# A change to a kernel

A Trainium2 kernel in Tile. Each change is traced through the code before it is run; then its result is given, and at the end why.

## The inputs

From the reference program:

~~~python
D_MODEL = 1024
BATCH = 1
SEQ = 512
DEPTH = 2
GRID_W = 64
CTX_LEN = 256
N_MIXERS = 4
HEAD_DIM = 64
ATTN_SCALE = HEAD_DIM ** -0.5
ROPE_THETA = 10000.0
NORM_EPS = 1e-6
Q_BLOCK = 128
N_MOD = 6
DA_HEADS = D_MODEL // (2 * HEAD_DIM)
NA_HEADS = D_MODEL // HEAD_DIM
NA_ROWS_MAX = 8
NA_COLS = 16
LRU_WIDTH = D_MODEL
LRU_BLOCK = 256
LRU_BLOCKS = LRU_WIDTH // LRU_BLOCK
LRU_CONV = 4
LRU_C = 8.0
GQA_Q_HEADS = D_MODEL // HEAD_DIM
GQA_KV_HEADS = GQA_Q_HEADS // 4
D_FF = 4 * D_MODEL
N_MIXERS_2 = 2
N_ATT_LAYERS = (DEPTH + 1) // 2
N_SSM_LAYERS = DEPTH // 2
ATT_HEADS = 16
ATT_KV_HEADS = 4
ATT_GROUP = ATT_HEADS // ATT_KV_HEADS
ATT_DIM = ATT_HEADS * HEAD_DIM
ATT_IN_DIM = ATT_DIM + 2 * ATT_KV_HEADS * HEAD_DIM
WINDOW = 128
BLOCK = 128
SPAN = BLOCK + 2 * WINDOW
ROPE_BASE = 10000.0
ROPE_AXIS_DIM = HEAD_DIM // 2
SSM_D_INNER = 2 * D_MODEL
SSM_HEAD_DIM = 64
SSM_HEADS = SSM_D_INNER // SSM_HEAD_DIM
SSM_GROUPS = 4
SSM_GROUP_HEADS = SSM_HEADS // SSM_GROUPS
def setup_inputs(seed=0):
    out = dict(first_inputs(seed))
    for name, value in second_inputs(seed + 1).items():
        if name != "x":
            out[name + "_2"] = value
    return out
def setup_inputs(seed=0):
    import zlib
    import numpy as np
    out = dict(_drawn_inputs(seed))
    spreads = {}
    factors = {'norm1_g': 8.0,
     'norm2_g': 4.361,
     'a_q_norm_g': 8.0,
     'a_k_norm_g': 8.0,
     'a_lambda_q1': 8.0,
     'a_lambda_k1': 8.0,
     'a_lambda_q2': 8.0,
     'a_lambda_k2': 8.0,
     'a_subln_g': 8.0,
     'b_q_norm_g': 8.0,
     'b_k_norm_g': 8.0,
     'b_rpb': 54.398,
     'ctx_2': 6.304,
     'c_ctx_2': 3.811,
     'b_mod_2': 3.087,
     'att_sink_2': 8.0,
     'ssm_conv_b_2': 8.0,
     'ssm_d_2': 8.0,
     'ssm_norm_g_2': 33.51}
    for name, (base, spread) in spreads.items():
        noise = np.random.default_rng([zlib.crc32(name.encode()), seed]).standard_normal(out[name].shape)
        drawn = base * np.exp(spread * noise) if base else spread * noise
        out[name] = jnp.asarray(drawn.astype(out[name].dtype))
    for name, factor in factors.items():
        out[name] = (out[name] * factor).astype(out[name].dtype)
    return out
~~~

## The kernel

This version passes the check below. Parts that the changes do not touch are left out, as marked.

~~~python
import math
from contextlib import ExitStack
import numpy as np
import concourse.bass as bass
from concourse import mybir
from concourse.masks import make_identity
F32 = mybir.dt.float32
F32R = mybir.dt.float32r
AF = mybir.ActivationFunctionType
ALU = mybir.AluOpType
AX = mybir.AxisListType
PSUM = bass.MemoryType.PSUM
D = 1024
KC = 8
TL = 512
TC = 256
NEG = -1.0e30
LAT = (0, 0, TL)
LA = (0, 0, 256)
LB = (0, 256, 256)
CTX = (1, 0, TC)
# ... lines 22 to 33 left out
def _w2(w):
    k = w.shape[0] // 512
    return np.ascontiguousarray(w.reshape(k, 4, 128, 2, 2, 256).transpose(0, 3, 2, 4, 1, 5))
def _wmod(w):
    return np.ascontiguousarray(w.reshape(KC, 128, 24, 256).transpose(2, 1, 0, 3))
def _rope_da():
    t = np.arange(TL)
    row, col = (t % 8).astype(np.float32), (t // 8).astype(np.float32)
# ... lines 42 to 49 left out
def _rope_gqa():
    t = np.arange(TL)
    row, col = (t // 64).astype(np.float32), (t % 64).astype(np.float32)
# ... lines 53 to 61 left out
NA_LO = (0, 0, 1, 2)
NA_HI = (2, 3, 4, 4)
NA_W = tuple(128 * (b - a) for a, b in zip(NA_LO, NA_HI))
def _na_bias(rpb):
# ... lines 66 to 68 left out
    cs = np.clip(c - 8, 0, 48)
# ... lines 70 to 85 left out
def _tri():
    i = np.arange(128)
    f = (i[:, None] <= i[None, :]).astype(np.float32)
    return np.ascontiguousarray(np.stack([f, f.T], 1))
def _rep(v):
    v = np.asarray(v).reshape(1, -1)
    return np.ascontiguousarray(np.repeat(v, 128, axis=0))
def pack(i):
    i = {k: _np(v) for k, v in i.items()}
    o = {}
    x = i["x"][0].reshape(8, 64, D).transpose(1, 0, 2).reshape(TL, D)
# ... lines 97 to 99 left out
    o["cv"] = np.ascontiguousarray(np.stack(
# ... lines 101 to 106 left out
    o["w2"] = np.stack([_w2(w) for w in (*i["w_mlp2"], *i["ff_w2_2"])])
    u = []
    for w in (i["a_w_qkv"][0], i["b_w_qkv"][0]):
        w = w.reshape(D, 3, 8, 128)
        u += [_wB(w[:, :, h].reshape(D, 384)) for h in range(8)]
# ... lines 112 to 118 left out
    o["subg"] = np.ascontiguousarray(i["a_subln_g"][0].reshape(128, 1))
    c, s = _rope_da()
    c2, s2 = _rope_gqa()
    o["rope"] = np.ascontiguousarray(np.stack([c, s, c2, s2], 1))
    o["nab"] = _na_bias(i["b_rpb"][0])
    o["gmask"] = _gqa_mask()
    o["sink"] = _rep(i["att_sink_2"][0])
    w = i["ssm_w_in_2"][0]
    z, xs, b, c = w[:, :2048], w[:, 2048:4096], w[:, 4096:4608], w[:, 4608:5120]
    cols = []
    for g in range(4):
        cols += [xs[:, 512 * g:512 * g + 512], b[:, 128 * g:128 * g + 128], c[:, 128 * g:128 * g + 128],
                 z[:, 512 * g:512 * g + 512]]
    o["ws"] = _wA(np.concatenate(cols, 1))
    o["wdt"] = np.ascontiguousarray(w[:, 5120:].reshape(KC, 128, 64).transpose(1, 0, 2))
    cw = np.concatenate([i["ssm_conv_w_2"][0], i["ssm_conv_b_2"]], 0)
    cw = _vec(cw, 24)
    order = [j for g in range(4) for j in (4 * g, 4 * g + 1, 4 * g + 2, 4 * g + 3, 16 + g, 20 + g)]
    o["conv"] = np.ascontiguousarray(cw[:, :, order].transpose(0, 2, 1))
    o["dtb"] = np.ascontiguousarray(i["ssm_dt_bias_2"][0].reshape(64, 1))
# ... lines 139 to 145 stand in the diff
    def __init__(self, tc, I, out, es):
        self.tc, self.nc, self.I, self.out = tc, tc.nc, I, out
        self.es = es
        pool = lambda name, bufs, **k: es.enter_context(tc.tile_pool(name=name, bufs=bufs, **k))
        self.cp = pool("const", 1)
        self.wp = pool("w", 1)
        self.xp = pool("x", KC)
        self.ap = pool("a", 2 * KC)
        self.np_ = pool("n", 1)
        self.sm = pool("small", 6)
        self.mm = pool("mm", 2, space=PSUM)
        self.tp = pool("tp", 2, space=PSUM)
        self.dram = pool("dram", 1, space=bass.MemoryType.DRAM)
        self.k = 0
        self.modT = {}
        self.modq = []
        self.turn = 0
    def nm(self, s="t"):
        self.k += 1
        return f"{s}{self.k}"
    def scope(self, name, bufs, **k):
        return self.tc.tile_pool(name=name, bufs=bufs, reuse_waits="tile", **k)
    def load(self, pool, key, shape=None, ap=None, eng=None):
        src = self.I[key] if ap is None else ap
        shape = list(src.shape) if shape is None else shape
        t = pool.tile(shape, F32, name=self.nm(key), tag=self.nm(key))
        (eng or self.nc.scalar).dma_start(t, src)
        return t
    def small(self, n=1, tag="sm"):
        return self.sm.tile([128, n], F32, name=self.nm("sm"), tag=f"{tag}{n}")
    def consts(self):
# ... lines 177 to 179 left out
        self.ident = cp.tile([128, 128], F32, name="ident")
        make_identity(nc, self.ident)
        self.ones = cp.tile([128, 128], F32, name="ones")
        nc.gpsimd.memset(self.ones, 1.0 / 1024.0)
        self.eps6 = cp.tile([128, 1], F32, name="eps6")
        nc.gpsimd.memset(self.eps6, 1e-6)
        self.eps5 = cp.tile([128, 1], F32, name="eps5")
        nc.gpsimd.memset(self.eps5, 1e-5)
        self.cv = self.load(cp, "cv")
        self.bmod = self.load(cp, "bmod")
        self.ng = self.load(cp, "ng")
        self.lng = self.load(cp, "lng")
# ... lines 192 to 196 left out
    def sigmoid(self, out, x, tmp):
        nc = self.nc
        nc.gpsimd.tensor_scalar(tmp, x, -80.0, None, op0=ALU.max)
        nc.scalar.activation(tmp, tmp, AF.Exp, scale=-1.0)
        nc.scalar.activation(tmp, tmp, AF.Ln, bias=1.0)
        nc.scalar.activation(out, tmp, AF.Exp, scale=-1.0)
    def mod_start(self, l):
        self.modT[l] = self.cp.tile([128, 48, 2], F32, name=f"modT{l}")
    def mod_piece(self, l, c):
        nc = self.nc
        with self.tc.high_priority():
            raw = self.wp.tile([128, KC, 256], F32, name=self.nm("wmod"), tag="wr", bufs=2)
# ... lines 209 to 215 left out
            row = self.np_.tile([128, 256], F32, name=self.nm("mrow"), tag="mrow", bufs=1)
            nc.scalar.copy(row, ps)
            pt = self.tp.tile([128, 256], F32, name=self.nm("mpt"), tag="tp")
# ... lines 219 to 229 left out
    def wload(self, src):
        nc = self.nc
        _, two, a, b = src.shape
        raw = self.wp.tile([128, two, a, b], F32, name=self.nm("wr"), tag="wr", bufs=2)
        nc.sync.dma_start(raw, src)
        r = []
        for s in range(two):
            hi = self.wp.tile([128, a, b], F32R, name=self.nm("wh"), tag="wh", bufs=4)
            lo = self.wp.tile([128, a, b], F32R, name=self.nm("wl"), tag="wl", bufs=4)
            nc.scalar.copy(hi, raw[:, s])
            nc.vector.tensor_sub(lo, raw[:, s], hi)
            r.append((hi, lo))
        self.pump()
        return r
    def mm3(self, ps, lh, ll, rh, rl, first, last):
        mm = self.nc.tensor.matmul
        mm(ps, lh, rh, start=first, stop=False)
        mm(ps, lh, rl, start=False, stop=False)
        mm(ps, ll, rh, start=False, stop=last)
# ... lines 249 to 251 left out
    def xtile(self, s):
        pool, n = (self.xp, TL) if s == 0 else (self.cxp, TC)
        return pool.tile([128, n], F32, name=self.nm("x"), tag=f"x{s}", bufs=KC)
# ... lines 255 to 266 left out
    def ntile(self, n):
        return self.np_.tile([128, n], F32, name=self.nm("n"), tag="n", bufs=4)
    def bcast(self, ap, n, last):
        return ap.unsqueeze(2).to_broadcast([128, n, last])
    def colsum(self, x, r, square):
        nc = self.nc
        _, o, n = r
        c = slice(o, o + n)
        acc = self.np_.tile([128, n], F32, name=self.nm("acc"), tag="acc", bufs=2)
# ... lines 276 to 287 left out
        ps = self.tp.tile([128, 512], F32, name=self.nm("nps"), tag="tp")
# ... lines 289 to 292 left out
        rs = self.np_.tile([128, n], F32, name=self.nm("rs"), tag="rs", bufs=2)
        nc.scalar.activation(rs, ps, AF.Ln, bias=eps)
        nc.scalar.activation(rs, rs, AF.Exp, scale=-0.5)
# ... lines 296 to 300 left out
        A = self.sm.tile([128, KC], F32, name=self.nm("A"), tag="A", bufs=6)
        nc.vector.scalar_tensor_tensor(A, self.mod(l, 3 * which + 1, s), 1.0, self.ng[:, l, which], op0=ALU.add, op1=ALU.mult)
        sh = self.mod(l, 3 * which, s)
        rs = self.rstd(self.colsum(x, r, True), n, self.eps6)
# ... lines 305 to 309 left out
    def gemm(self, pool, piece, a, r, nk, sub, cols):
        _, o, n = r
        t = slice(o, o + n)
        ps = pool.tile([128, 512], F32, name=self.nm("ps"), tag="mm")
        hi, lo = piece[sub]
        for k in range(nk):
            self.mm3(ps[:, :n], hi[:, k, cols], lo[:, k, cols], a[k][0][:, t], a[k][1][:, t], k == 0, k == nk - 1)
        return ps[:, :n]
    def add_gated(self, x, m, r, ps, g):
        c = slice(r[1], r[1] + r[2])
        self.nc.vector.scalar_tensor_tensor(x[r[0]][m][:, c], ps, g[:, m:m + 1], x[r[0]][m][:, c], op0=ALU.mult, op1=ALU.add)
    def mlp(self, l, x, a, head, tail, done=None):
# ... lines 322 to 324 left out
        H = slice(0, 128)
# ... lines 326 to 339 left out
                            h[s][k] = (hp.tile([128, w], F32R, name=self.nm("hh"), tag=f"hh{s}", bufs=8),
                                       hp.tile([128, w], F32R, name=self.nm("hl"), tag=f"hl{s}", bufs=8))
# ... lines 342 to 370 left out
        H = slice(0, 128)
# ... lines 372 to 391 left out
        nc.scalar.activation(y, y, AF.Exp, scale=-0.5)
# ... lines 393 to 397 left out
    def qkv_tile(self, pieces, a, i, c0=0):
        s, tok = (0, slice(i * 128, i * 128 + 128)) if i < 4 else (1, slice((i - 4) * 128, (i - 4) * 128 + 128))
        ps = self.mm.tile([128, 384], F32, name=self.nm("qkv"), tag="mm")
# ... lines 401 to 408 left out
        nb = len(pairs)
        for b0 in range(0, nb, 2):
            bs = range(b0, min(b0 + 2, nb))
            pt = self.tp.tile([128, len(bs), 2, 128], F32, name=self.nm("pt"), tag="tp")
# ... lines 413 to 421 left out
        mm = self.nc.tensor.matmul
        mm(out, q[0][rows, qc], k[0][rows, kc], start=True, stop=False)
        mm(out, q[0][rows, qc], k[1][rows, kc], start=False, stop=False)
        mm(out, q[1][rows, qc], k[0][rows, kc], start=False, stop=True)
# ... lines 426 to 455 left out
                    raw = p.tile([128, 2, 4, 64], F32, name=self.nm("raw"), tag="raw", bufs=2)
                    xc = p.tile([128, 2, 4, 64], F32, name=self.nm("xc"), tag="xc", bufs=2)
# ... lines 458 to 489 left out
                            S = sp.tile([128, 1024], F32, name=self.nm("S"), tag="s")
# ... lines 491 to 505 left out
                            pt = self.tp.tile([128, per, 128], F32, name=self.nm("pt"), tag="tp")
# ... lines 507 to 520 left out
                    pt = self.tp.tile([128, ng * 128], F32, name=self.nm("pt"), tag="tp")
# ... lines 522 to 529 left out
        nt = nk // 128
        S = S[:, 512 - w:768]
# ... lines 532 to 541 left out
        nc.scalar.activation(e, e if w else S, AF.Exp, bias=mx, accum_out=sums[:, 0:1])
# ... lines 543 to 550 left out
            pt = self.tp.tile([128, t1 - t0, 128], F32, name=self.nm("pt"), tag="tp")
# ... lines 552 to 557 left out
    def neighbourhood(self, a, o):
        nc, tc = self.nc, self.tc
        with self.scope("na", 1) as p, self.scope("nas", 2, space=PSUM) as sp:
# ... lines 561 to 568 left out
            for u in range(8):
# ... lines 570 to 575 left out
                    raw = p.tile([128, 2, nh, 64], F32, name=self.nm("raw"), tag="raw", bufs=2)
                    xc = p.tile([128, 2, nh, 64], F32, name=self.nm("xc"), tag="xc", bufs=2)
# ... lines 578 to 593 left out
                for qt in range(4):
# ... lines 595 to 599 left out
                    for m in range(2):
                        rows = slice(64 * m, 64 * m + 64)
                        S = sp.tile([128, 1024], F32, name=self.nm("S"), tag="s")
# ... lines 603 to 608 left out
    def gqa(self, a, o):
        nc, tc = self.nc, self.tc
        with self.scope("ga", 1) as p, self.scope("gas", 2, space=PSUM) as sp:
# ... lines 612 to 615 left out
            for g in range(4):
                pieces = [self.wload(self.I["wqkv"][16 + g, kh]) for kh in range(2)]
                V = p.tile([128, 6, 64], F32, name=self.nm("V"), tag="V", bufs=2)
                R = [[p.tile([128, 512], F32R, name=self.nm("R"), tag="r", bufs=5) for _ in range(2)] for _ in range(2)]
                A = [[p.tile([128, 768], F32R, name=self.nm("A"), tag="t", bufs=4) for _ in range(2)] for _ in range(2)]
                K = [p.tile([128, 768], F32R, name=self.nm("K"), tag="k", bufs=3) for _ in range(2)]
                for i0 in (0, 2, 4):
                    raw = p.tile([128, 2, 6, 64], F32, name=self.nm("raw"), tag="raw", bufs=2)
# ... lines 624 to 630 left out
                    if i0 < 4:
                        xc = p.tile([128, 2, 6, 64], F32, name=self.nm("xc"), tag="xc", bufs=1)
# ... lines 633 to 648 left out
                for qt in range(6):
                    q = slice(128 * qt, 128 * qt + 128)
                    lo, hi = (max(qt - 1, 0), min(qt + 2, 4)) if qt < 4 else (0, 0)
                    w = 128 * (hi - lo)
                    for pr in range(2):
                        pv = self.tp.tile([128, 128], F32, name=self.nm("pv"), tag="tp")
                        for hh in range(2):
                            rows = slice(64 * hh, 64 * hh + 64)
                            S = sp.tile([128, 1024], F32, name=self.nm("S"), tag="s")
# ... lines 658 to 660 left out
                            vs = [V[:, j] for j in [*range(lo, hi), 4, 5]]
                            h = 4 * g + 2 * pr + hh
                            self.soft_pv(p, S, w, self.gmask(mask, qt, w), sink[:, h:h + 1], vs, pv, hh)
                        s, c = (0, q) if qt < 4 else (1, slice(128 * (qt - 4), 128 * (qt - 4) + 128))
                        nc.scalar.copy(ots[s][pr][:, c], pv)
# ... lines 666 to 670 left out
    def layer_norm(self, x, r, l, which, a=None, ml=None, part=None, scale=None):
        nc = self.nc
        s, o, n = r
        c = slice(o, o + n)
        g, b = self.lng[:, l, 2 * which], self.lng[:, l, 2 * which + 1]
        col = lambda t, k: t[:, k:k + 1]
        if a is not None:
            Ag, Bs = (self.sm.tile([128, KC], F32, name=self.nm("A"), tag="A", bufs=6) for _ in range(2))
            sc, sh = self.mod(ml, part + 1, s), self.mod(ml, part, s)
            nc.vector.scalar_tensor_tensor(Ag, sc, 1.0, g, op0=ALU.add, op1=ALU.mult)
            nc.vector.scalar_tensor_tensor(Bs, sc, 1.0, b, op0=ALU.add, op1=ALU.mult)
            nc.vector.tensor_add(Bs, Bs, sh)
        if scale is not None:
            g2, b2 = (self.sm.tile([128, KC], F32, name=self.nm("A"), tag="A", bufs=6) for _ in range(2))
            nc.vector.tensor_scalar(g2, g, scale, None, op0=ALU.mult)
            nc.vector.tensor_scalar(b2, b, scale, None, op0=ALU.mult)
# ... lines 687 to 690 left out
        rs = self.rstd(self.colsum(x, r, True), n, self.eps5)
        for kc in range(KC):
            xk = x[kc][:, c]
            nc.vector.tensor_mul(xk, xk, rs)
            if a is not None:
                t = self.ntile(n)
                nc.scalar.activation(t, xk, AF.Identity, scale=col(Ag, kc), bias=col(Bs, kc))
                self.split(t, a[kc][0][:, c], a[kc][1][:, c])
        for kc in range(KC):
            xk = x[kc][:, c]
            (nc.vector if a is None else nc.gpsimd).tensor_scalar(xk, xk, col(g, kc), col(b, kc), op0=ALU.mult, op1=ALU.add)
    def mod2(self, x, a, r, l, part):
        nc = self.nc
        s, o, n = r
        c = slice(o, o + n)
        A = self.sm.tile([128, KC], F32, name=self.nm("A"), tag="A", bufs=6)
        nc.vector.tensor_scalar(A, self.mod(l, part + 1, s), 1.0, None, op0=ALU.add)
        sh = self.mod(l, part, s)
        for kc in range(KC):
# ... lines 710 to 784 stand in the diff
        w = self.conv[:, ci]
        nc.vector.tensor_scalar(out, raw[:, 0:n], w[:, 0:1], w[:, 5:6], op0=ALU.mult, op1=ALU.add)
        for j in range(1, 5):
            nc.vector.scalar_tensor_tensor(out, raw[:, j:j + n], w[:, j:j + 1], out, op0=ALU.mult, op1=ALU.add)
        t = self.ntile(n)
        self.sigmoid(t, out, t)
        nc.gpsimd.tensor_mul(out, out, t)
# ... lines 792 to 798 stand in the diff
        v = lambda t: t.rearrange("p (h d) -> p h d", h=8)
        self.S0 = self.dram.tile([4, 128, 2, 512], F32, name="S0")
        with self.scope("sc", 1) as p, self.scope("scp", 4, space=PSUM) as yp:
            for g in range(4):
                f = []
                for k in range(3):
# ... lines 805 to 812 stand in the diff
                Bt = p.tile([128, 2, 128], F32, name=self.nm("Bt"), tag="Bt", bufs=2)
                for i in range(2):
                    nc.tensor.transpose(pb[:, i], f[4][:, 128 * i:128 * i + 128], self.ident)
                nc.scalar.copy(Bt, pb)
                st = {}
                for i in range(2):
                    pt = self.tp.tile([128, 512], F32, name=self.nm("pt"), tag="tp")
                    for j in range(4):
                        nc.tensor.transpose(pt[:, 128 * j:128 * j + 128], f[j][:, 128 * i:128 * i + 128], self.ident)
                    for d in range(2):
                        xd = p.tile([128, 512], F32, name=self.nm("xd"), tag="xd", bufs=3)
                        nc.vector.tensor_mul(v(xd), v(pt), self.bcast(self.dtd[:, 4 + i, 32 * d + 8 * g:32 * d + 8 * g + 8], 8, 64))
                        ps = yp.tile([128, 512], F32, name=self.nm("st"), tag="y")
                        nc.tensor.matmul(ps, Bt[:, i], xd, start=True, stop=True)
                        st[i, d] = ps
                S = p.tile([128, 2, 512], F32, name=self.nm("S"), tag="S", bufs=2)
                for d, (i0, i1) in enumerate(((0, 1), (1, 0))):
                    t = p.tile([128, 512], F32, name=self.nm("s0"), tag="s0", bufs=2)
# ... lines 831 to 962 stand in the diff
    with ExitStack() as es:
        P = Prog(tc, I, out, es)
        P.consts()
        def dump(x):
            for s in x:
                for kc, t in enumerate(x[s]):
                    nc.sync.dma_start(dbg[:, kc, TL * s:TL * s + (TL, TC)[s]], t)
        cs = ExitStack()
        P.cxp = cs.enter_context(tc.tile_pool(name="cx", bufs=KC, side="right"))
        P.cap = cs.enter_context(tc.tile_pool(name="ca", bufs=2 * KC, side="right"))
        for l in range(4):
            P.mod_start(l)
        R3 = (LA, LB, CTX)
        def load_x(s, key):
            x = []
            for kc in range(KC):
                t = P.xtile(s)
                nc.scalar.dma_start(t, I[key][:, kc])
                x.append(t)
            return x
        def spill(x, s):
            d = P.dram.tile([128, KC, (TL, TC)[s]], F32, name=P.nm("spill"), tag=P.nm("spill"))
            for kc in range(KC):
                nc.sync.dma_start(d[:, kc], x[kc])
            def back():
                y = []
                for kc in range(KC):
                    t = P.xtile(s)
                    nc.sync.dma_start(t, d[:, kc])
                    y.append(t)
                return y
            return back
        def ops(*ss):
            return {s: P.operands(s) for s in ss}
        x = {0: load_x(0, "x"), 1: load_x(1, "ctx")}
        for c in (0, 4, 1, 5, 2, 6, 3, 7):
            P.mod_piece(0, c)
        P.modq = [(l, c) for l in range(4) for c in range(24) if l or c >= 8]
        a = ops(0, 1)
        for r in R3:
            P.rms_mod(x[r[0]], a[r[0]], r, 0, 0)
        o = {0: [], 1: []}
        P.diff_attention(a, o)
        a = {s: P.split_all(o[s], s) for s in o}
        x = {0: load_x(0, "x"), 1: load_x(1, "ctx")}
        a2 = {}
        def norm_after(l, which):
            def f(r):
                if r[0] not in a2:
# ... lines 1012 to 1019 left out
        a, a2 = a2, {}
# ... lines 1021 to 1025 left out
        a, a2 = a2, {}
        back = spill(x[0], 0)
        o = {0: []}
        P.neighbourhood(a, o)
        a = {0: P.split_all(o[0], 0)}
        x = {0: back()}
        P.out_proj(1, 1, x, a, (LA, LB), norm_after(1, 1))
        if stop == "xa1":
            dump(x)
            cs.close()
            return
        a, a2 = a2, {}
        ctx2 = load_x(1, "ctx2")
        P.mlp(1, x, a, (LA, LB), (LA, LB))
        for kc in range(KC):
            t = P.ntile(TL)
            nc.scalar.copy(t.rearrange("p (r c) -> p r c", r=8), x[0][kc].rearrange("p (c r) -> p r c", r=8))
            nc.vector.tensor_copy(x[0][kc], t)
        if stop == "l1":
            dump(x)
            cs.close()
# ... lines 1047 to 1049 left out
        for r in (CTX, LA, LB):
            P.mod2(x[r[0]], a[r[0]], r, 2, 0)
        back = {s: spill(x[s], s) for s in x}
        o = {0: [], 1: []}
        P.gqa(a, o)
        a = {s: P.split_all(o[s], s) for s in o}
        x = {s: back[s]() for s in back}
        for s in x:
            for t in x[s]:
                nc.gpsimd.tensor_scalar(t, t, ALPHA, None, op0=ALU.mult)
        def ln_after(l, which, ml, part, scale):
            def f(r):
                if r[0] not in a2:
                    a2[r[0]] = P.operands(r[0])
                P.layer_norm(x[r[0]], r, l, which, a2[r[0]], ml, part, scale)
            return f
        P.out_proj(2, 2, x, a, R3, ln_after(0, 0, 2, 3, ALPHA))
        if stop == "ha0":
            dump(x)
            cs.close()
            return
        a, a2 = a2, {}
        P.mlp(2, x, a, R3, (CTX, LA, LB), ln_after(0, 1, 3, 0, ALPHA))
        if stop == "h0":
            dump(x)
            cs.close()
# ... lines 1076 to 1089 stand in the diff
        a, a2 = a2, {}
        def last(r):
            P.layer_norm(x[0], r, 1, 1)
            for kc in range(KC):
                nc.sync.dma_start(out[:, kc, r[1]:r[1] + r[2]], x[0][kc][:, r[1]:r[1] + r[2]])
        P.mlp(3, x, a, (LA, LB), (LA, LB), last)
def kernel(**inputs):
    import concourse.bacc as _bacc
    import concourse.tile as _tile
    from concourse.bass_utils import run_bass_kernel_spmd as _run
    nc = _bacc.Bacc("TRN2", target_bir_lowering=False, num_devices=1)
    arrays = pack(inputs)
    I = {n: nc.dram_tensor(n, v.shape, F32, kind="ExternalInput").ap() for n, v in arrays.items()}
    out = nc.dram_tensor("out", (128, KC, TL), F32, kind="ExternalOutput").ap()
    with _tile.TileContext(nc) as tc:
        build(tc, I, out)
    r = _run(nc, [arrays], core_ids=[0])
    y = np.asarray(r.results[0]["out"])
    return np.ascontiguousarray(y.transpose(2, 1, 0).reshape(1, TL, D))
~~~

## The check

Each version is built for the chip and then run in the instruction-level simulator with its race detector on. The run must end, and the outputs must be finite and agree with the reference within bounds. A version can fail by a data race, a semaphore race, a deadlock, NaN or inf, wrong values, a read of memory that it has not written, or a refusal by the build. The simulator fills memory that was never written with NaN and refuses most reads of bytes that still belong to an earlier tile. Tile gives a tile its slot at its first write; tiles of one tag take their slots in the order in which the code first writes them, while other ready work may be reordered; a deadlock over slots is found when the kernel is built. The race detector takes semaphore waits and drains, with what follows from them, as order. Queue order serves between TensorE's matmuls and transposes, except in the row-tile case below; on another engine it does not order a compute instruction's write after an earlier compute instruction's read, whatever the distance. It also counts as data races, when nothing orders them, two engines on one PSUM bank and 32-partition quadrant, reads included; two matmuls from different row tiles of one tiling mode into one bank and quadrant; and two Pool instructions in which different Q7 cores both read or both write the same 16 partitions, the cores being counted from each operand's start partition. A wait on an engine's compute instruction covers its earlier compute instructions. Most reads of SBUF or PSUM bytes last written under another tensor's name are refused, padding included.

## Change 1, to the kernel above

~~~diff
--- before.py
+++ after.py
@@ -139,7 +139,8 @@
     o["alog"] = _rep(i["ssm_a_log_2"][0])
     o["dskip"] = _vec(np.repeat(i["ssm_d_2"][0], 64), 16)
     o["sng"] = _vec(i["ssm_norm_g_2"][0], 16)
-    o["wso"] = _w2(i["ssm_w_out_2"][0])
+    o["wso"] = np.ascontiguousarray(
+        i["ssm_w_out_2"][0].reshape(2, 2, 4, 128, 4, 256).transpose(4, 0, 3, 1, 2, 5))
     o["tri"] = _tri()
     return o
 class Prog:
@@ -710,75 +711,86 @@
             t = self.ntile(n)
             nc.scalar.activation(t, x[kc][:, c], AF.Identity, scale=A[:, kc:kc + 1], bias=sh[:, kc:kc + 1])
             self.split(t, a[kc][0][:, c], a[kc][1][:, c])
-    def ssm_dt(self, p, a):
+    def ssm_consts(self, p, q):
         nc = self.nc
         big = lambda name: p.tile([128, 6, 64], F32, name=name)
-        self.DT, self.Acs, self.dtd, self.eTot = big("DT"), big("Acs"), big("dtd"), big("eTot")
+        self.dtd, self.eTot, self.nb = big("dtd"), big("eTot"), p.tile([128, 4, 64], F32, name="nb")
         self.tri = self.load(p, "tri")
         self.conv = self.load(p, "conv")
         self.dsk = self.load(p, "dskip")
         self.sng = self.load(p, "sng")
-        with self.scope("dt", 1) as q:
-            raw = self.load(q, "wdt")
-            dtb = self.load(q, "dtb")
-            an = self.load(q, "alog")
-            hi = q.tile([128, KC, 64], F32R, name="dth")
-            lo = q.tile([128, KC, 64], F32R, name="dtl")
-            nc.scalar.copy(hi, raw)
-            nc.vector.tensor_sub(lo, raw, hi)
-            one = q.tile([128, 128], F32, name="one")
-            nc.gpsimd.memset(one, 1.0)
-            nc.scalar.activation(an, an, AF.Exp)
-            dtT = q.tile([64, 768], F32, name="dtT")
-            for s, o, n in ((0, 0, TL), (1, TL, TC)):
-                ps = self.mm.tile([128, 512], F32, name=self.nm("ps"), tag="mm")
-                for k in range(KC):
-                    self.mm3(ps[:64, :n], hi[:, k], lo[:, k], a[s][k][0], a[s][k][1], k == 0, k == KC - 1)
-                nc.scalar.activation(dtT[:, o:o + n], ps[:64, :n], AF.Identity, bias=dtb)
-            pt = self.tp.tile([128, 6, 64], F32, name=self.nm("pt"), tag="tp")
-            for i in range(6):
-                nc.tensor.transpose(pt[:, i], dtT[:, 128 * i:128 * i + 128], self.ident[:64, :64])
-            t, e, u, v = (q.tile([128, 6, 64], F32, name=f"sp{k}") for k in range(4))
-            nc.vector.tensor_copy(t, pt)
-            nc.scalar.activation(e, t, AF.Abs)
-            nc.scalar.activation(e, e, AF.Exp, scale=-1.0)
-            nc.vector.tensor_scalar(u, e, 2.0, None, op0=ALU.add)
-            nc.vector.reciprocal(u, u)
-            nc.vector.tensor_mul(e, e, u)
-            nc.vector.tensor_mul(u, e, e)
-            nc.vector.tensor_scalar(v, u, 1.0 / 17.0, None, op0=ALU.mult)
-            for k in (15, 13, 11, 9, 7, 5, 3):
-                nc.vector.scalar_tensor_tensor(v, v, 1.0 / k, u, op0=ALU.add, op1=ALU.mult)
-            nc.vector.scalar_tensor_tensor(v, v, 1.0, e, op0=ALU.add, op1=ALU.mult)
-            nc.vector.tensor_scalar(t, t, 0.0, None, op0=ALU.max)
-            nc.vector.scalar_tensor_tensor(self.DT, v, 2.0, t, op0=ALU.mult, op1=ALU.add)
-            A = t
-            nc.vector.scalar_tensor_tensor(A, self.DT, -1.0, an.unsqueeze(1).to_broadcast([128, 6, 64]), op0=ALU.mult, op1=ALU.mult)
-            pa = self.tp.tile([128, 6, 64], F32, name=self.nm("pa"), tag="tp")
-            pt = self.tp.tile([128, 6, 64], F32, name=self.nm("pt"), tag="tp")
-            for i in range(6):
-                for d in range(2):
-                    c = slice(32 * d, 32 * d + 32)
-                    nc.tensor.matmul(pa[:, i, c], self.tri[:, d], A[:, i, c], start=True, stop=True)
-                nc.tensor.matmul(pt[:, i], one, A[:, i], start=True, stop=True)
-            nc.scalar.copy(self.Acs, pa)
-            nc.scalar.activation(self.eTot, pt, AF.Exp)
-            nc.vector.tensor_sub(v, pt, self.Acs)
-            nc.scalar.activation(v, v, AF.Exp)
-            nc.vector.tensor_mul(self.dtd, v, self.DT)
-            pr = self.tp.tile([64, 512], F32, name=self.nm("pr"), tag="tp")
-            for i in range(4):
-                for d in range(2):
-                    nc.tensor.matmul(pr[32 * d:32 * d + 32, 128 * i:128 * i + 128], A[:, i, 32 * d:32 * d + 32], self.tri[:, d],
-                                     start=True, stop=True, tile_position=(0, 32 * d))
-            rw = q.tile([64, 2, 512], F32, name="rw")
-            nc.scalar.copy(rw[:, 0], pr)
-            nc.scalar.activation(rw[:, 1], pr, AF.Exp)
-            self.rows = self.dram.tile([64, 2, 512], F32, name="rows")
-            nc.sync.dma_start(self.rows, rw)
+        raw = self.load(q, "wdt")
+        self.dtb = self.load(q, "dtb")
+        self.an = self.load(q, "alog")
+        hi = q.tile([128, KC, 64], F32R, name="dth")
+        lo = q.tile([128, KC, 64], F32R, name="dtl")
+        nc.scalar.copy(hi, raw)
+        nc.vector.tensor_sub(lo, raw, hi)
+        self.wdt = (hi, lo)
+        self.one = q.tile([128, 128], F32, name="one")
+        nc.gpsimd.memset(self.one, 1.0)
+        nc.scalar.activation(self.an, self.an, AF.Exp)
+        self.rows = self.dram.tile([2, 32, 2, 512], F32, name="rows")
+    def ssm_dt(self, q, a, s):
+        nc = self.nc
+        i0, nt = ((0, 4), (4, 2))[s]
+        n = 128 * nt
+        ts = slice(i0, i0 + nt)
+        hi, lo = self.wdt
+        dtT = q.tile([64, n], F32, name=self.nm("dtT"), tag="dtT", bufs=1)
+        ps = self.mm.tile([128, 512], F32, name=self.nm("ps"), tag="mm")
+        for k in range(KC):
+            self.mm3(ps[:64, :n], hi[:, k], lo[:, k], a[k][0], a[k][1], k == 0, k == KC - 1)
+        nc.scalar.activation(dtT, ps[:64, :n], AF.Identity, bias=self.dtb)
+        pt = self.tp.tile([128, nt, 64], F32, name=self.nm("pt"), tag="tp")
+        for i in range(nt):
+            nc.tensor.transpose(pt[:, i], dtT[:, 128 * i:128 * i + 128], self.ident[:64, :64])
+        t, e, u, v, dt, acs = (q.tile([128, nt, 64], F32, name=self.nm("sp"), tag=f"sp{k}", bufs=1) for k in range(6))
+        nc.vector.tensor_copy(t, pt)
+        nc.scalar.activation(e, t, AF.Abs)
+        nc.scalar.activation(e, e, AF.Exp, scale=-1.0)
+        nc.vector.tensor_scalar(u, e, 2.0, None, op0=ALU.add)
+        nc.vector.reciprocal(u, u)
+        nc.vector.tensor_mul(e, e, u)
+        nc.vector.tensor_mul(u, e, e)
+        nc.vector.tensor_scalar(v, u, 1.0 / 17.0, None, op0=ALU.mult)
+        for k in (15, 13, 11, 9, 7, 5, 3):
+            nc.vector.scalar_tensor_tensor(v, v, 1.0 / k, u, op0=ALU.add, op1=ALU.mult)
+        nc.vector.scalar_tensor_tensor(v, v, 1.0, e, op0=ALU.add, op1=ALU.mult)
+        nc.vector.tensor_scalar(t, t, 0.0, None, op0=ALU.max)
+        nc.vector.scalar_tensor_tensor(dt, v, 2.0, t, op0=ALU.mult, op1=ALU.add)
+        A = t
+        nc.vector.scalar_tensor_tensor(A, dt, -1.0, self.an.unsqueeze(1).to_broadcast([128, nt, 64]), op0=ALU.mult, op1=ALU.mult)
+        pa = self.tp.tile([128, nt, 64], F32, name=self.nm("pa"), tag="tp")
+        pt = self.tp.tile([128, nt, 64], F32, name=self.nm("pt"), tag="tp")
+        for i in range(nt):
+            for d in range(2):
+                c = slice(32 * d, 32 * d + 32)
+                nc.tensor.matmul(pa[:, i, c], self.tri[:, d], A[:, i, c], start=True, stop=True)
+            nc.tensor.matmul(pt[:, i], self.one, A[:, i], start=True, stop=True)
+        nc.scalar.copy(acs, pa)
+        nc.scalar.activation(self.eTot[:, ts], pt, AF.Exp)
+        nc.vector.tensor_sub(v, pt, acs)
+        nc.scalar.activation(v, v, AF.Exp)
+        nc.vector.tensor_mul(self.dtd[:, ts], v, dt)
+        if s:
+            return
+        nc.vector.tensor_scalar(dt, dt, 1.2e-38, None, op0=ALU.max)
+        nc.scalar.activation(dt, dt, AF.Ln)
+        nc.vector.tensor_sub(self.nb, dt, acs)
+        pr = self.tp.tile([64, 512], F32, name=self.nm("pr"), tag="tp")
+        for i in range(4):
+            for d in range(2):
+                nc.tensor.matmul(pr[32 * d:32 * d + 32, 128 * i:128 * i + 128], A[:, i, 32 * d:32 * d + 32], self.tri[:, d],
+                                 start=True, stop=True, tile_position=(0, 32 * d))
+        rw = q.tile([64, 2, 512], F32, name="rw")
+        nc.scalar.copy(rw[:, 0], pr)
+        nc.scalar.activation(rw[:, 1], pr, AF.Exp)
+        for d in range(2):
+            nc.sync.dma_start(self.rows[:, :, d].rearrange("k h t -> h k t"), rw[32 * d:32 * d + 32])
     def conv_silu(self, pool, out, ps, n, ci):
         nc = self.nc
-        raw = pool.tile([128, 516], F32, name=self.nm("raw"), tag="craw", bufs=1)
+        raw = pool.tile([128, n + 4], F32, name=self.nm("raw"), tag="craw", bufs=2)
         nc.gpsimd.memset(raw[:, 0:2], 0.0)
         nc.gpsimd.memset(raw[:, n + 2:n + 4], 0.0)
         nc.scalar.copy(raw[:, 2:n + 2], ps)
@@ -792,7 +804,7 @@
     def state(self, out, prev, e, ps):
         nc = self.nc
         v = lambda t: t.rearrange("p (h d) -> p h d", h=8)
-        nc.vector.tensor_mul(v(out), v(prev), self.bcast(e, 8, 64))
+        nc.gpsimd.tensor_mul(v(out), v(prev), self.bcast(e, 8, 64))
         nc.vector.tensor_add(out, out, ps)
     def ssm_ctx(self, a):
         nc = self.nc
@@ -805,8 +817,8 @@
                     src = self.I["ws"][5 * g + k]
                     piece = self.wload(src if k < 2 else src[:, 0:1])
                     for j in range(2 if k < 2 else 1):
-                        ps = self.gemm(self.mm, piece, a[1], CTX, KC, j, slice(0, 128))
-                        t = p.tile([128, TC], F32, name=self.nm("xc"), tag="xc", bufs=7)
+                        ps = self.gemm(self.mm, piece, a, CTX, KC, j, slice(0, 128))
+                        t = p.tile([128, TC], F32, name=self.nm("xc"), tag="xc", bufs=10)
                         self.conv_silu(p, t, ps, TC, 6 * g + 2 * k + j)
                         f.append(t)
                 pb = self.tp.tile([128, 2, 128], F32, name=self.nm("pb"), tag="tp")
@@ -831,132 +843,146 @@
                     nc.scalar.copy(t, st[i0, d])
                     self.state(S[:, d], t, self.eTot[:, 4 + i1, 32 * d + 8 * g:32 * d + 8 * g + 8], st[i1, d])
                 nc.sync.dma_start(self.S0[g], S)
-    def ssm_lat(self, a, x, l):
+    def ssm_front(self, p, a, g):
+        nc = self.nc
+        H = slice(0, 128)
+        y = p.tile([128, 4, TL], F32, name=self.nm("y"), tag="y", bufs=2)
+        f = [y[:, j] for j in range(4)] + [p.tile([128, TL], F32, name=self.nm("bc"), tag="bc", bufs=4) for _ in range(2)]
+        for k in (2, 0, 1):
+            piece = self.wload(self.I["ws"][5 * g + k])
+            for j in range(2):
+                ps = self.gemm(self.mm, piece, a, LAT, KC, j, H)
+                self.conv_silu(p, f[2 * k + j], ps, TL, 6 * g + 2 * k + j)
+        zs = []
+        for k in range(2):
+            piece = self.wload(self.I["ws"][5 * g + 3 + k])
+            for j in range(2):
+                ps = self.gemm(self.mm, piece, a, LAT, KC, j, H)
+                z, t = p.tile([128, TL], F32, name=self.nm("z"), tag="z", bufs=6), self.ntile(TL)
+                nc.scalar.copy(z, ps)
+                self.sigmoid(t, z, t)
+                nc.gpsimd.tensor_mul(z, z, t)
+                zs.append(z)
+        return y, f[4], f[5], zs
+    def ssm_scan(self, p, yp, g, y, BT, CT, zs):
         nc = self.nc
         v = lambda t: t.rearrange("p (h d) -> p h d", h=8)
+        Bt = p.tile([128, 4, 128], F32, name=self.nm("Bt"), tag="Bt", bufs=1)
+        G = p.tile([128, 2, 4, 128], F32, name=self.nm("G"), tag="G", bufs=1)
+        pb = self.tp.tile([128, 4, 128], F32, name=self.nm("pb"), tag="tp")
+        pg = yp.tile([128, 4, 128], F32, name=self.nm("pg"), tag="y")
+        for i in range(4):
+            c = slice(128 * i, 128 * i + 128)
+            nc.tensor.transpose(pb[:, i], BT[:, c], self.ident)
+            nc.tensor.matmul(pg[:, i], BT[:, c], CT[:, c], start=True, stop=True)
+        nc.scalar.copy(Bt, pb)
+        for d in range(2):
+            nc.vector.tensor_mul(G[:, d], pg, self.tri[:, d].unsqueeze(1).to_broadcast([128, 4, 128]))
+        xt = p.tile([128, 4, 512], F32, name=self.nm("xt"), tag="xt", bufs=1)
+        for i in range(4):
+            pt = self.tp.tile([128, 512], F32, name=self.nm("pt"), tag="tp")
+            for j in range(4):
+                nc.tensor.transpose(pt[:, 128 * j:128 * j + 128], y[:, j, 128 * i:128 * i + 128], self.ident)
+            nc.scalar.copy(xt[:, i], pt)
+        S = {}
+        order = ((0, 1, 2, 3), (3, 2, 1, 0))
+        hs = lambda d: slice(32 * d + 8 * g, 32 * d + 8 * g + 8)
+        for d in range(2):
+            S[d, order[d][0]] = s = self.xtile(0)
+            nc.sync.dma_start(s, self.S0[g, :, d])
+        for k in range(3):
+            for d in range(2):
+                i = order[d][k]
+                xd = p.tile([128, 512], F32, name=self.nm("xd"), tag="xd", bufs=2)
+                nc.gpsimd.tensor_mul(v(xd), v(xt[:, i]), self.bcast(self.dtd[:, i, hs(d)], 8, 64))
+                ps = yp.tile([128, 512], F32, name=self.nm("st"), tag="y")
+                nc.tensor.matmul(ps, Bt[:, i], xd, start=True, stop=True)
+                S[d, order[d][k + 1]] = t = self.xtile(0)
+                self.state(t, S[d, i], self.eTot[:, i, hs(d)], ps)
+        acc = p.tile([128, TL], F32, name=self.nm("acc"), tag="acc", bufs=1)
+        for pr in range(4):
+            h0 = 8 * g + 2 * pr
+            fc = slice(128 * pr, 128 * pr + 128)
+            yd = yp.tile([128, 4, 128], F32, name=self.nm("yd"), tag="y")
+            for hh in range(2):
+                M = p.tile([128, 2, 4, 128], F32, name=self.nm("M"), tag="M", bufs=3)
+                nc.sync.dma_start(M.rearrange("p d a b -> p (d a b)"),
+                                  self.rows[0, h0 + hh].rearrange("d t -> (d t)").partition_broadcast(128))
+                for d in range(2):
+                    for c in range(4):
+                        (nc.gpsimd if d else nc.vector).tensor_scalar(
+                            M[:, d, c], M[:, d, c], self.nb[:, c, 32 * d + h0 + hh:32 * d + h0 + hh + 1], 80.0,
+                            op0=ALU.add, op1=ALU.min)
+                nc.scalar.activation(M, M, AF.Exp)
+                nc.vector.tensor_mul(M, M, G)
+                nc.vector.tensor_add(M[:, 0], M[:, 0], M[:, 1])
+                for c in range(4):
+                    nc.tensor.matmul(yd[64 * hh:64 * hh + 64, c], xt[:, c, 128 * pr + 64 * hh:128 * pr + 64 * hh + 64], M[:, 0, c],
+                                     start=True, stop=True, tile_position=(0, 64 * hh))
+            yk = y[:, pr]
+            nc.vector.scalar_tensor_tensor(yk, yk, self.dsk[:, 4 * g + pr:4 * g + pr + 1], yd.rearrange("p a b -> p (a b)"),
+                                           op0=ALU.mult, op1=ALU.add)
+            er = p.tile([128, 2, 512], F32, name=self.nm("er"), tag="er", bufs=2)
+            for hh in range(2):
+                nc.sync.dma_start(er[64 * hh:64 * hh + 64].rearrange("p d t -> p (d t)"),
+                                  self.rows[1, h0 + hh].rearrange("d t -> (d t)").partition_broadcast(64))
+            for d in range(2):
+                yo = yp.tile([128, 512], F32, name=self.nm("yo"), tag="y")
+                for c in range(4):
+                    cs = slice(128 * c, 128 * c + 128)
+                    nc.tensor.matmul(yo[:, cs], S[d, c][:, fc], CT[:, cs], start=True, stop=True)
+                nc.vector.tensor_mul(er[:, d], yo, er[:, d])
+                nc.gpsimd.tensor_add(yk, yk, er[:, d])
+            nc.vector.tensor_mul(yk, yk, zs[pr])
+            if pr:
+                t = self.ntile(TL)
+                nc.scalar.activation(t, yk, AF.Square)
+                nc.vector.tensor_add(acc, acc, t)
+            else:
+                nc.scalar.activation(acc, yk, AF.Square)
+        ps = self.tp.tile([128, 512], F32, name=self.nm("nps"), tag="tp")
+        nc.tensor.matmul(ps, self.ones, acc, start=True, stop=True)
+        rs = self.ntile(TL)
+        nc.scalar.activation(rs, ps, AF.Ln, bias=self.eps5, scale=2.0)
+        nc.scalar.activation(rs, rs, AF.Exp, scale=-0.5)
+        nc.vector.tensor_mul(y, y, rs.unsqueeze(1).to_broadcast([128, 4, TL]))
+        nc.sync.dma_start(self.yn[g], y)
+    def ssm_lat(self, a):
+        self.yn = self.dram.tile([4, 128, 4, TL], F32, name="yn")
+        with self.scope("sl", 1) as p, self.scope("slp", 4, space=PSUM) as yp:
+            f = self.ssm_front(p, a, 0)
+            for g in range(4):
+                nxt = self.ssm_front(p, a, g + 1) if g < 3 else None
+                self.ssm_scan(p, yp, g, *f)
+                f = nxt
+    def ssm_out(self, l, x, tail, done):
+        nc = self.nc
         gate = self.mod(l, 2, 0)
-        PE = {mybir.EngineType.PE}
-        with self.scope("sl", 1) as p, self.scope("slp", 4, space=PSUM) as yp:
+        with self.scope("sw", 1) as p, self.scope("swp", 4, space=PSUM) as pp:
+            ya = []
             for g in range(4):
-                f = []
-                for k in range(3):
-                    piece = self.wload(self.I["ws"][5 * g + k])
-                    for j in range(2):
-                        ps = self.gemm(self.mm, piece, a, LAT, KC, j, slice(0, 128))
-                        t = p.tile([128, TL], F32, name=self.nm("xs"), tag="xs" if k < 2 else "bc", bufs=5 if k < 2 else 2)
-                        self.conv_silu(p, t, ps, TL, 6 * g + 2 * k + j)
-                        f.append(t)
-                BT, CT = f[4], f[5]
-                Bt = p.tile([128, 4, 128], F32, name=self.nm("Bt"), tag="Bt", bufs=1)
-                pb = self.tp.tile([128, 4, 128], F32, name=self.nm("pb"), tag="tp")
-                pg = yp.tile([128, 4, 128], F32, name=self.nm("pg"), tag="y")
-                for i in range(4):
-                    c = slice(128 * i, 128 * i + 128)
-                    nc.tensor.transpose(pb[:, i], BT[:, c], self.ident)
-                    nc.tensor.matmul(pg[:, i], BT[:, c], CT[:, c], start=True, stop=True)
-                nc.scalar.copy(Bt, pb)
-                G = []
-                for d in range(2):
-                    t = p.tile([128, 4, 128], F32, name=self.nm("G"), tag="G", bufs=2)
-                    nc.vector.tensor_mul(t, pg, self.tri[:, d].unsqueeze(1).to_broadcast([128, 4, 128]))
-                    G.append(t)
-                xt = p.tile([128, 4, 512], F32, name=self.nm("xt"), tag="xt", bufs=1)
-                for i in range(4):
-                    pt = self.tp.tile([128, 512], F32, name=self.nm("pt"), tag="tp")
-                    for j in range(4):
-                        nc.tensor.transpose(pt[:, 128 * j:128 * j + 128], f[j][:, 128 * i:128 * i + 128], self.ident)
-                    nc.scalar.copy(xt[:, i], pt)
-                S = {}
-                for d, order in enumerate(((0, 1, 2, 3), (3, 2, 1, 0))):
-                    hs = slice(32 * d + 8 * g, 32 * d + 8 * g + 8)
-                    s = p.tile([128, 512], F32, name=self.nm("S"), tag="S", bufs=8)
-                    nc.sync.dma_start(s, self.S0[g, :, d])
-                    S[d, order[0]] = s
-                    for k in range(3):
-                        i = order[k]
-                        xd = p.tile([128, 512], F32, name=self.nm("xd"), tag="xd", bufs=2)
-                        nc.gpsimd.tensor_mul(v(xd), v(xt[:, i]), self.bcast(self.dtd[:, i, hs], 8, 64))
-                        ps = yp.tile([128, 512], F32, name=self.nm("st"), tag="y")
-                        nc.tensor.matmul(ps, Bt[:, i], xd, start=True, stop=True)
-                        t = p.tile([128, 512], F32, name=self.nm("S"), tag="S", bufs=8)
-                        self.state(t, S[d, i], self.eTot[:, i, hs], ps)
-                        S[d, order[k + 1]] = t
-                ys = []
-                acc = p.tile([128, TL], F32, name=self.nm("acc"), tag="acc", bufs=1)
-                for pr in range(4):
-                    h0 = 8 * g + 2 * pr
-                    fc = slice(128 * pr, 128 * pr + 128)
-                    xdt = []
-                    for d in range(2):
-                        t = p.tile([128, 4, 2, 64], F32, name=self.nm("xt"), tag="xdt", bufs=3)
-                        nc.gpsimd.tensor_mul(t, xt[:, :, fc].rearrange("p i (h d) -> p i h d", h=2),
-                                             self.DT[:, 0:4, 32 * d + h0:32 * d + h0 + 2].unsqueeze(3).to_broadcast([128, 4, 2, 64]))
-                        xdt.append(t)
-                    yd = yp.tile([128, 4, 128], F32, name=self.nm("yd"), tag="y")
-                    for hh in range(2):
-                        M = []
-                        for d in range(2):
-                            row = 32 * d + h0 + hh
-                            t = p.tile([128, 4, 128], F32, name=self.nm("M"), tag="M", bufs=3)
-                            nc.sync.dma_start(t.rearrange("p a b -> p (a b)"), self.rows[row, 0].partition_broadcast(128))
-                            for c in range(4):
-                                nc.vector.tensor_scalar(t[:, c], t[:, c], self.Acs[:, c, row:row + 1], 0.0, op0=ALU.subtract, op1=ALU.min)
-                            nc.scalar.activation(t, t, AF.Exp)
-                            nc.vector.tensor_mul(t, t, G[d])
-                            M.append(t)
-                        with self.tc.manual_schedule(engines=PE):
-                            for c in range(4):
-                                for d in range(2):
-                                    nc.tensor.matmul(yd[64 * hh:64 * hh + 64, c], xdt[d][:, c, hh], M[d][:, c], start=d == 0, stop=d == 1,
-                                                     tile_position=(0, 64 * hh))
-                    y = f[pr]
-                    nc.vector.scalar_tensor_tensor(y, y, self.dsk[:, 4 * g + pr:4 * g + pr + 1], yd.rearrange("p a b -> p (a b)"),
-                                                   op0=ALU.mult, op1=ALU.add)
-                    for d in range(2):
-                        yo = yp.tile([128, 512], F32, name=self.nm("yo"), tag="y")
-                        for c in range(4):
-                            cs = slice(128 * c, 128 * c + 128)
-                            nc.tensor.matmul(yo[:, cs], S[d, c][:, fc], CT[:, cs], start=True, stop=True)
-                        er = p.tile([128, 512], F32, name=self.nm("er"), tag="er", bufs=2)
-                        for hh in range(2):
-                            nc.sync.dma_start(er[64 * hh:64 * hh + 64], self.rows[32 * d + h0 + hh, 1].partition_broadcast(64))
-                        nc.vector.tensor_mul(er, yo, er)
-                        nc.gpsimd.tensor_add(y, y, er)
-                    if pr % 2 == 0:
-                        zp = self.wload(self.I["ws"][5 * g + 3 + pr // 2])
-                    ps = self.gemm(self.mm, zp, a, LAT, KC, pr % 2, slice(0, 128))
-                    zt, t = self.ntile(TL), self.ntile(TL)
-                    nc.scalar.copy(zt, ps)
-                    self.sigmoid(t, zt, t)
-                    nc.gpsimd.tensor_mul(zt, zt, t)
-                    nc.vector.tensor_mul(y, y, zt)
-                    t = self.ntile(TL)
-                    if pr:
-                        nc.scalar.activation(t, y, AF.Square)
-                        nc.vector.tensor_add(acc, acc, t)
-                    else:
-                        nc.scalar.activation(acc, y, AF.Square)
-                    ys.append(y)
-                ps = self.tp.tile([128, 512], F32, name=self.nm("nps"), tag="tp")
-                nc.tensor.matmul(ps, self.ones, acc, start=True, stop=True)
-                rs = self.ntile(TL)
-                nc.scalar.activation(rs, ps, AF.Ln, bias=self.eps5, scale=2.0)
-                nc.scalar.activation(rs, rs, AF.Exp, scale=-0.5)
-                ya = []
-                for pr in range(4):
-                    y = ys[pr]
-                    gn = self.sng[:, 4 * g + pr:4 * g + pr + 1]
-                    nc.vector.tensor_mul(y, y, rs)
-                    hi = p.tile([128, TL], F32R, name=self.nm("yh"), tag="yh", bufs=4)
-                    lo = p.tile([128, TL], F32R, name=self.nm("yl"), tag="yl", bufs=4)
+                for k in range(4):
+                    y = p.tile([128, TL], F32, name=self.nm("yr"), tag="yr", bufs=4)
+                    nc.sync.dma_start(y, self.yn[g, :, k])
+                    gn = self.sng[:, 4 * g + k:4 * g + k + 1]
+                    hi = p.tile([128, TL], F32R, name=self.nm("yh"), tag="yh", bufs=16)
+                    lo = p.tile([128, TL], F32R, name=self.nm("yl"), tag="yl", bufs=16)
                     nc.scalar.activation(hi, y, AF.Copy, scale=gn)
                     nc.vector.scalar_tensor_tensor(lo, y, gn, hi.bitcast(F32), op0=ALU.mult, op1=ALU.subtract)
                     ya.append((hi, lo))
-                pieces = [self.wload(self.I["wso"][g, mh]) for mh in range(2)]
-                for m in range(KC):
-                    mh, q = divmod(m, 4)
-                    ps = self.gemm(self.mm, pieces[mh], ya, LAT, 4, q // 2, slice(128 * (q % 2), 128 * (q % 2) + 128))
-                    nc.vector.scalar_tensor_tensor(x[m], ps, gate[:, m:m + 1], x[m], op0=ALU.mult, op1=ALU.add)
+            for mp in range(4):
+                pieces = sum((self.wload(self.I["wso"][mp, kh]) for kh in range(2)), [])
+                for r in (tail if mp == 3 else (LAT,)):
+                    c = slice(r[1], r[1] + r[2])
+                    for j in range(2):
+                        cols = slice(128 * j, 128 * j + 128)
+                        ps = pp.tile([128, 512], F32, name=self.nm("ps"), tag="mm")
+                        for k in range(16):
+                            hi, lo = pieces[k // 4]
+                            self.mm3(ps[:, :r[2]], hi[:, k % 4, cols], lo[:, k % 4, cols], ya[k][0][:, c], ya[k][1][:, c], k == 0, k == 15)
+                        self.add_gated(x, 2 * mp + j, r, ps[:, :r[2]], gate)
+                    if mp == 3:
+                        done(r)
 def build(tc, I, out, stop=None, dbg=None):
     nc = tc.nc
     ALPHA = 2.0 ** 0.5
@@ -1076,14 +1102,17 @@
             return
         a, a2 = a2, {}
         with P.scope("so", 1) as so:
-            P.ssm_dt(so, a)
-            P.ssm_ctx(a)
+            back = spill(x[0], 0)
+            with P.scope("dt", 1) as q:
+                P.ssm_consts(so, q)
+                for s in (1, 0):
+                    P.ssm_dt(q, a[s], s)
+            P.ssm_ctx(a[1])
             cs.close()
-            x = {0: x[0]}
-            P.ssm_lat(a[0], x[0], 3)
-        a2 = {}
-        for r in (LA, LB):
-            ln_after(1, 0, 3, 3, ALPHA)(r)
+            P.ssm_lat(a[0])
+            x = {0: back()}
+            a2 = {}
+            P.ssm_out(3, x, (LA, LB), ln_after(1, 0, 3, 3, ALPHA))
         if stop == "ha1":
             dump(x)
             return
~~~

### Trace

1. Hunks, in order.
- `pack`: `wso` becomes [4, 2, 128, 2, 4, 256].
- `ssm_dt` splits into `ssm_consts` (pools `so` and `dt`) and `ssm_dt(q, a, s)`. Tags are `dtT` and `sp0..5`, each with one buffer. There is a new `nb`, and `rows` is now [2, 32, 2, 512] in DRAM.
- `conv_silu`: `craw` is n+4 wide, with 2 buffers.
- `state`: the multiply moves to Pool.
- `ssm_ctx`: takes `a` directly; `xc` gets 10 buffers.
- `ssm_lat`: becomes front (y 2, bc 4, z 6 buffers), scan (M 3, er 2, S in `xtile`) and `ssm_out` (yr 4, yh/yl 16, four PSUM banks).
- `build`: spill of x[0], new call order, LN as the `done` callback.

2. `wso`. Row 2048 splits as (kh, two, kc, p) and the column as (mp, 256). `transpose(4, 0, 3, 1, 2, 5)` gives [mp, kh, p, two, kc, 256], so `wload` sees [128, 2, 4, 256]. For k=0, piece 0 and kc 0 hold rows 0..127. For k=9, `pieces[2]`, kc 1 means kh=1, two=0, which starts at row 1024+128=1152=9·128. For k=15, piece 3, kc 3 starts at row 1920. `ya` is appended by g then k, so entry 4g+k is channel 512g+128k. The four pairs fill the four `wh` slots, and the next mp's first write waits for release. Indices agree.

3. `ssm_dt`, s=1 first. `i0, nt` = (4, 2), n=256, `ts` = 4:6. `ps[:64, :256]` takes `a[1][k]`. It writes `eTot[:, 4:6]` and `dtd[:, 4:6]`, then returns. s=0 writes 0:4. All six tile-columns have writers before `ssm_ctx` and the scan read them. The `tp` uses per call are the transposed `pt`, then `pa`, `pt` and, for s=0 only, `pr` in two slots: the first `pt` is freed by `tensor_copy(t, pt)`, and `pa`/`pt` by the subtraction and its neighbours, before `pr` is needed. No cycle.

4. Does `dt` get overwritten by its logarithm too early? `tensor_mul(self.dtd[:, ts], v, dt)` precedes `tensor_scalar(dt, dt, 1.2e-38...)`, and Tile emits the waits for that write after the read. The floor 1.2e-38 is a normal fp32 number, so Ln is finite. `nb` [128, 4, 64] is written in whole by `tensor_sub(self.nb, dt, acs)`.

5. `rows`. `rw[32d:32d+32]` is [32, 2, 512] as (h, k, t). `self.rows[:, :, d].rearrange("k h t -> h k t")` is the same shape. The reader `self.rows[0, h0 + hh]` is [d, t], contiguous 1024, into M seen as (d a b) = 1024. h0+hh runs 0..31. Both d halves are written before any scan. `self.wdt`, `self.one`, `self.an` and `self.dtb` live in `q` and are used only inside its `with`; `nb`, `dtd` and `eTot` live in `so`. Closed.

6. Arithmetic of M. Old: exp(min(row−Acs, 0))·G, applied to x·DT. New: exp(min(row + ln dt − Acs, 80))·G, applied to x. On the kept triangle row−Acs ≤ 0 up to rounding, so 80 does not bind. On the masked triangle the value is at most e^80 ≈ 5.5e34, finite, and times G=0 gives 0. Does adding the two directions lose anything? Both multiply the same `xt`, and the old accumulation over d summed the same products. The diagonal is kept in both `tri` halves as before. Equal values.

7. `yd` matmuls. Each is `start=True, stop=True` into its own columns, outputs at partitions 0..63 and 64..127 with tile positions (0, 0) and (0, 64). The row tile is the same, the quadrants differ, and no group is left open, so cleared written-bits harm nothing: the Trainium skill's PSUM page says `first_mm` clears bits and not data. Removing `manual_schedule` therefore removes no needed order. The DVE read of `yd` depends on all eight.

8. Pool operands. `state` multiplies `prev` (an `xtile`, or `t` copied by `scalar.copy(t, st[i0, d])`) by `eTot`; both are SBUF, and PSUM `ps` stays with the vector add. The Pool half of the M loop is `M[:, 1, c]` with `nb` as pointer scalar, all SBUF. `tensor_add(yk, yk, er[:, d])` is SBUF too. All start at partition 0 over 128 partitions, so each Q7 core keeps its own 16. Vector products reading `yo`, `pg` or `yd` take one PSUM tensor each. Legal.

9. Does `z` deadlock with 6 slots? front(0) writes z0..z3; front(1) wants z4..z7 before scan(0) in code. z4 and z5 fit. z6 needs z0 freed, by scan(0) pr=0 `tensor_mul(yk, yk, zs[pr])`; z7 needs z1 freed, at pr=1. What does scan(0) need that sits behind z6 or z7? z6's and z7's gemm outputs hold both `mm` slots, but scan uses `self.tp` and `yp` only. The `n` tag is the closer case: sigmoid's `t` for z6 and z7 must be first written before scan(0)'s `n` tiles. At pr=0 scan takes no `ntile` (`activation(acc, yk, AF.Square)`); at pr=1 the `ntile` comes after the z1 multiply. So the chain runs mul pr=0 → z6 → t6, mul pr=1 → z7 → t7 → scan's t. No loop back.

10. Middle trip, front(2) with scan(1). z0..z3 are dead. z8, z9 take the two free slots; z10 and z11 await scan(1) pr=0 and 1, the same chain. y(2) needs y(0), released by the `yn[0]` DMA at the end of scan(0), coded earlier; `bc` 4 holds two groups. Last trip g=3 has no front. M (3), er (2), xd (2), `xt`, G, Bt and acc (1) have first writes and last reads within one scan. No cycle.

11. `xtile(0)` in the scan: 2 initial plus 6 states = 8 = KC. The old x[0] tiles are released after the spill DMAs; after the spill nothing in the printed path reads them until `x = {0: back()}`. S tiles of scan(g) die at their `yo` matmuls, and `back()` comes after scan(3). S[d, 0..3] all have a writer: order (3, 2, 1, 0) loads 3 and writes 2, 1, 0.

12. Never-written bytes. `craw`: memsets cover 0:2 and n+2:n+4, the copy covers 2:n+2, and reads reach column n+3. y has its four parts written by k=0, 1. er has both 64-partition halves loaded. `yn[g]` is stored before `yr` loads it. Complete.

13. `ssm_out`. mp 0..2 run LAT; mp 3 runs LA (both j), then `done(LA)`, then LB. At `done(LA)` all eight x blocks have their LA columns final, and LB work touches columns 256..511. The closure reads `x` and `a2` as reassigned before the call. `ones` is 1/1024 with `scale=2.0`, giving the mean over 512. PSUM: mm 2 + tp 2 + slp or swp 4 = 8.

14. SBUF. Old `sl`: xs 10, bc 4, craw 2, Bt 2, G 4, xt 8, S 16, xd 4, acc 2, xdt 6, M 6, er 4, yh 8, yl 8 = 84 KiB. New: y 16, bc 8, z 12, craw 4, Bt 2, G 4, xt 8, xd 4, acc 2, M 12, er 8 = 80 KiB. `sw` is 72. `so` falls by 2 KiB (`DT`, `Acs`, `dtd` and `eTot` at 6 down to `dtd`, `eTot` and `nb` at 4). In the `ssm_ctx` phase the scope is near 32 KiB beside 24 KiB of context pools. Fits where the old one did.

15. Modulation: `wload` calls are 20 in the fronts plus 8 in `ssm_out`, 28 as before, and `gate` is fetched later than it was. `self.mod` is left out, but its pieces can only be earlier relative to the read.

16. Weighing. No fault survives. The riskiest new access is z6/z7 in six slots; it closes because the pr=0 branch takes no `ntile` and the pr=1 multiply stands before `t = self.ntile(TL)`. The forecast is that the version passes; the remaining doubt is the scheduler's handling of that tight chain.

Verdict before the run: it passes the check (chance of passing: 86 in 100).

### Result

The version passed the check.

## Why change 1 passed

A near version produced NaN or inf:

~~~text
NonfiniteError: dt.float32@M6153_31859_set:[[1024, 128], [1, 1024]]_acted has 21603 nonfinite elements, 16.481781005859375%
~~~

From that version to this one:

~~~diff
--- before.py
+++ after.py
@@ -909,8 +909,11 @@
                 nc.sync.dma_start(M.rearrange("p d a b -> p (d a b)"),
                                   self.rows[0, h0 + hh].rearrange("d t -> (d t)").partition_broadcast(128))
-                nbv = self.nb.rearrange("p c (d h) -> p d c h", d=2)[:, :, :, h0 + hh]
-                nc.gpsimd.tensor_tensor(M, M, nbv.unsqueeze(3).to_broadcast([128, 2, 4, 128]), op=ALU.add)
+                for d in range(2):
+                    for c in range(4):
+                        (nc.gpsimd if d else nc.vector).tensor_scalar(
+                            M[:, d, c], M[:, d, c], self.nb[:, c, 32 * d + h0 + hh:32 * d + h0 + hh + 1], 80.0,
+                            op0=ALU.add, op1=ALU.min)
                 nc.scalar.activation(M, M, AF.Exp)
-                nc.vector.scalar_tensor_tensor(M, M, 3.0e38, G, op0=ALU.min, op1=ALU.mult)
+                nc.vector.tensor_mul(M, M, G)
                 nc.vector.tensor_add(M[:, 0], M[:, 0], M[:, 1])
                 for c in range(4):
~~~

The place most easily broken is the Exp of M. On the triangle that `G` later zeroes, row − Acs is positive and grows with the accumulated decay, so the exponent has no natural bound there. The old kernel was protected by `op0=ALU.subtract, op1=ALU.min` with 0.0 before its Exp. This version clamps with `80.0` and `op1=ALU.min`, also before `nc.scalar.activation(M, M, AF.Exp)`. The largest result is then e^80 ≈ 5.5e34, finite in fp32, and `nc.vector.tensor_mul(M, M, G)` turns masked entries into 0.

The near version added `nbv` without a bound, ran Exp, and only afterwards took `op0=ALU.min` with 3.0e38. Its message names an M tile of 128 × 1024 with the suffix `_acted`: 21603 of 131072 elements, 16.48 %, nonfinite. The elements are likely on the masked triangle; the message does not give positions. The deciding rule is the stated check (NaN or inf fails a version, and the message shows that this covers an intermediate tile) together with fp32 range, so a later min comes too late for it. By the code that min would have made the values finite before the product with `G`; what a chip would return was not run.

On the kept triangle the exponent is ln dt plus a value at most 0 up to rounding, so 80 does not bind and the sums keep their values.

The trace in hindsight. The forecast was right. Step 6 decided it: it found the masked exponent held at 80 before Exp, so that the result is at most e^80 and `G` zeroes it; that min before Exp is what the near version lacked. Step 16 ranked the z6/z7 slots as the riskiest access instead; the pass settles that the build found no slot cycle there. The recounts agree: 84, 80, 72 and 32 KiB, 28 `wload` calls, 8 PSUM banks, 8 state tiles, row 1152 for k=9. Step 15 rested on the left-out `self.mod`, and said so.

To carry over. When a decay factor is moved into the exponent and the mask is applied after Exp, check that the exponent is bounded before Exp on the masked part too; a min after Exp does not prevent the inf that this check reports.
